# A change to a kernel

A Trainium2 kernel in raw Bass. Each change is traced through the code before it is run; then its result is given, and at the end why.

## The inputs

From the reference program:

~~~python
D_MODEL = 1024
BATCH = 1
SEQ = 256
DEPTH = 1
HEAD_DIM = 64
W_BR = D_MODEL // 2
N_BRANCH = 3
H_A = W_BR // HEAD_DIM
MOBA_BLOCK = 256
MOBA_TOPK = 3
MOBA_QCHUNK = 32
DIL_PAIRS = ((128, 1), (512, 4), (2048, 16))
N_DIL = len(DIL_PAIRS)
H_B = W_BR // HEAD_DIM
DIL_QCHUNK = 64
H_C = W_BR // HEAD_DIM
KV_C = 2
SWA_WINDOW = 128
N_BUCKETS = 32
REL_MAX_DIST = 2048
H_TOT = H_A + N_DIL * H_B + H_C
OFF_A = 0
OFF_B = H_A
OFF_C = H_A + N_DIL * H_B
EPS = 1e-6
NEG_INF = -1e30
SPLIT_SIZES = ([W_BR] * 4
               + [N_DIL * W_BR] * 3 + [W_BR]
               + [W_BR, KV_C * HEAD_DIM, KV_C * HEAD_DIM, W_BR]
               + [N_BRANCH * D_MODEL])
C_IN = int(sum(SPLIT_SIZES))
SPLIT_POINTS = [int(v) for v in np.cumsum(SPLIT_SIZES)[:-1]]
D_MIX = D_MODEL
ATTN_HEADS = (D_MIX // 2) // HEAD_DIM
ATTN_DIM = ATTN_HEADS * HEAD_DIM
CONV_DIM = D_MIX - ATTN_DIM
CONV_K = 3
IDX_HEADS = 8
IDX_DIM = 64
IDX_SCALE = (IDX_DIM ** -0.5) * (IDX_HEADS ** -0.5)
def setup_inputs(seed=0):
    out = dict(first_inputs(seed))
    for name, value in second_inputs(seed + 1).items():
        if name != "x":
            out[name + "_2"] = value
    return out
def setup_inputs(seed=0):
    import zlib
    import numpy as np
    out = dict(_drawn_inputs(seed))
    spreads = {}
    factors = {'ln_g': 3.984,
     'qk_g': 5.259,
     'sinks': 56.136,
     'norm1_g_2': 8.825,
     'q_norm_g_2': 64.0,
     'k_norm_g_2': 64.0,
     'kidx_norm_g_2': 48.888,
     'norm2_g_2': 8.0,
     'w_router_2': 3.931,
     'router_bias_2': 8.0,
     'w1_2': 3.971,
     'w3_2': 3.718,
     'w2_2': 3.7,
     'ws1_2': 3.541,
     'ws3_2': 3.36,
     'ws2_2': 3.353}
    for name, (base, spread) in spreads.items():
        noise = np.random.default_rng([zlib.crc32(name.encode()), seed]).standard_normal(out[name].shape)
        drawn = base * np.exp(spread * noise) if base else spread * noise
        out[name] = __import__('jax').numpy.asarray(drawn.astype(out[name].dtype))
    for name, factor in factors.items():
        out[name] = (out[name] * factor).astype(out[name].dtype)
    return out
~~~

## The kernel

This version passes the check below. Parts that the changes do not touch are left out, as marked.

~~~python
import math
import numpy as np
import concourse.bass as bass
from concourse import mybir
from contextlib import ExitStack
F32 = mybir.dt.float32
F32R = mybir.dt.float32r
I32 = mybir.dt.int32
ALU = mybir.AluOpType
ACT = mybir.ActivationFunctionType
AX = mybir.AxisListType
P = 128
TOK = 256
NT = TOK // P
DM = 1024
KT = DM // P
HD = 64
# ... lines 18 to 31 left out
CH = 512
# ... lines 33 to 36 left out
CHUNKS = (
# ... lines 38 to 67 left out
        for hf in range(2):
# ... lines 69 to 132 left out
        it = next((queue[k][0] for k in order if queue[k] and ready(queue[k][0]) <= now), None)
# ... lines 134 to 144 left out
        if it[0] in ("flip", "value"):
            us *= len(units_of(it[1]))
        if it[0] in ("score", "score_rest"):
# ... lines 148 to 150 left out
        if it[0] in ("turn", "turn_branch", "ada_out"):
# ... lines 152 to 162 left out
    for it in steps:
        if it[0] in SPLIT_OF and (SPLIT_OF[it[0]], it[1]) not in jobs:
            jobs.append((SPLIT_OF[it[0]], it[1]))
    s = []
    for it in steps:
        s.append(it)
        first = {("xmod", 0, 0, 1): 0, ("xlo", 0, 0, 1): 1, ("xmod", 0, 1, 0): 2, ("xlo", 0, 1, 0): 3}
        if it in first:
            s.append(("split",) + jobs[0] + (first[it],))
        if it in (("xsum", 1, 1), ("xlo", 1, 0, 1), ("value", 31)):
# ... lines 173 to 193 left out
def make_schedule():
    filled = first_block()
    s = [("start",), ("xsum", 0, 0), ("xscale", 0, 0), ("xsum", 0, 1), ("xturn", 0, 0), ("xmod", 0, 0, 0), ("xscale", 0, 1),
         ("xlo", 0, 0, 0), ("xmod", 0, 0, 1), ("xlo", 0, 0, 1), filled[0], ("xturn", 0, 1), ("xmod", 0, 1, 0), ("xlo", 0, 1, 0),
         ("xmod", 0, 1, 1), ("xlo", 0, 1, 1)] + filled[1:]
    def take(k):
        for _ in range(k):
            if groups:
                s.extend(groups.pop(0))
    s.insert(s.index(("half", "proj", len(CHUNKS) - 1, 1)) + 1, ("turn_merged", 0))
    s += [("half", "out1", 0, 0), ("turn_merged", 1), ("out1", 0, 0), ("out1", 0, 1), ("out1", 1, 0),
          ("xsum", 1, 0), ("xscale", 1, 0), ("half", "out1", 1, 1), ("xturn", 1, 0), ("xmod", 1, 0, 0), ("xlo", 1, 0, 0),
          ("out1", 1, 1), ("xsum", 1, 1), ("xmod", 1, 0, 1), ("xlo", 1, 0, 1), ("xscale", 1, 1), ("half", "proj2", 0, 0),
          ("xturn", 1, 1), ("xmod", 1, 1, 0), ("xlo", 1, 1, 0), ("xmod", 1, 1, 1), ("xlo", 1, 1, 1)]
    groups = [[("proj2", c, t)] for c in (0, 1, 2, 3, 5, 4, 6, 7) for t in range(NT)]
# ... lines 209 to 213 left out
    s.append(("turn2", 0))
# ... lines 215 to 221 left out
    s.append(("turn2", 1))
    for n in range(24, 32, 2):
        s += [("score", n), ("score", n + 1), ("score_rest", n), ("exp", n), ("score_rest", n + 1), ("exp", n + 1)]
        if n > 26:
            s += [("value", n - 4), ("value", n - 3)]
        if n > 24:
            s += [("flip", n - 2), ("flip", n - 1)]
        take(1)
    s += [("flip", 30), ("flip", 31)] + [("value", n) for n in range(28, 32)] + [("mix_conv",), ("turn_branch", 3)]
    s += [("out2", 0, 0), ("out2", 0, 1), ("out2", 1, 0), ("xsum", 2, 0), ("xscale", 2, 0), ("half", "out2", 1, 1),
          ("xturn", 2, 0), ("xmod", 2, 0, 0), ("xmod", 2, 0, 1), ("out2", 1, 1), ("xsum", 2, 1), ("route", 0), ("xscale", 2, 1),
          ("h2_turn", 0), ("xturn", 2, 1), ("xmod", 2, 1, 0), ("xmod", 2, 1, 1), ("route", 1), ("h2_turn", 1), ("router",)]
# ... lines 234 to 259 left out
RESULTS = [it[1:] if it[0] == "drain" else it for it in SCHEDULE if it[0] not in SPLIT_OF and it[0] not in ("branch", "half")]
HALVED = {it[1:] for it in SCHEDULE if it[0] == "half"}
FIRST_STEPS = {("out1", 1, 1): 6, ("out2", 1, 1): 6}
USE = {it: n for n, it in enumerate(BANKED)}
HEADS = [it[1] for it in SCHEDULE if it[0] == "score"]
UNITS = [(n, g) for n in HEADS for g in range(len(units_of(n)) if n < 24 else 1)]
UNIT = {ng: u for u, ng in enumerate(UNITS)}
N_BIAS = sum(n < 24 for n, _ in UNITS)
# ... lines 268 to 272 left out
for _it in SCHEDULE:
    if _it[0] == "turn":
        TURNS.append(_it)
    if _it[0] == "turn_branch":
# ... lines 277 to 279 left out
    if _it[0] == "xturn":
# ... lines 281 to 283 left out
    if _it[0] == "turn2":
        TURNS += [_it + (g, t) for g in TURNED_ROWS[_it[1]] for t in range(NT)]
TURN = {it: n for n, it in enumerate(TURNS)}
NORMED = [it for it in BANKED if (it[0] == "proj" and CHUNKS[it[1]][0] in ("q", "k", "kv"))
          or (it[0] == "proj2" and CHUNKS2[it[1]][0] in ("q2", "k2", "kiwi"))]
NTH_NORM = {it: n for n, it in enumerate(NORMED)}
GATED = [it for it in BANKED if it[0] == "proj" and CHUNKS[it[1]][0] == "silu"]
# ... lines 291 to 296 stand in the diff
N_LATE = 6
NV = 2 * N_EXP
NCOL = 4 * NT
MAX_WORK = N_EXP + TOK * 8 // (P + 1)
def build(nc, a, out):
    ctx = ExitStack()
    with ctx:
# ... lines 304 to 306 left out
        def S(name):
            if name not in sems:
                sems[name] = ctx.enter_context(nc.semaphore(name))
            return sems[name]
# ... lines 311 to 316 left out
        ones = sb("ones", [P, P])
# ... lines 318 to 320 left out
        g2 = sb("g2", [P, 3, HD])
# ... lines 322 to 325 left out
        mod = sb("mod_cols", [P, 4, KT])
# ... lines 327 to 331 left out
        qn = sb("qn", [P, 2, CH])
        attention = ExitStack()
        ring = sb("ring", [P, RING, 4096], F32, attention)
        w_parts = [sb(f"w_{z}", [P, KT, CH], F32R, attention) for z in ("hi", "lo")]
        a_parts = [sb(f"a_{z}", [P, KT, TOK], F32R, attention) for z in ("hi", "lo")]
        ada_acc = sb("ada_acc", [P, 2, CH], F32, attention)
        sq = sb("squares", [P, CH], F32, attention)
        L = sb("logits", [P, 2, 3, 386], F32, attention)
        PT = sb("probsT", [P, 2, 3, 384], F32, attention)
# ... lines 341 to 343 left out
        turned_x = [spare[:, 1152 + CH * r:1152 + CH * (r + 1)] for r in range(2)]
# ... lines 345 to 353 left out
        egate = sb("silu_gate", [P, CH], F32, first)
        gates = sb("branch_gates", [P, 2, CH], F32, first)
# ... lines 356 to 389 left out
        ranks = sb("ranks", [P, NT, NV], F32, routing)
# ... lines 391 to 433 left out
        bank = [ctx.enter_context(nc.psum_tensor(f"bank{i}", [P, 512], F32)) for i in range(8)]
        proj_b, score_b, flip_b, value_b, turn_b = bank[0:2], bank[2:4], bank[4:6], bank[6], bank[7]
        wide_b = [turn_b, score_b[0]]
        rows_b = [turn_b, value_b]
        acc_b, up_b, y_b = bank[0:4], bank[4:6], bank[6:8]
        hidden_b, turned_b = bank[4], bank[5]
# ... lines 440 to 485 left out
        def half_ready(eng, j, h):
            eng.wait_ge(S(f"ring_loaded_{j % RING}_{h}"), 16 * len(range(j % RING, j + 1, RING)))
# ... lines 488 to 491 left out
        def _(sp):
            d_rows = "(p k) n -> p k n"
            def load_half(j, h):
# ... lines 495 to 504 left out
                rows = slice(KT // 2 * h, KT // 2 * h + KT // 2)
                if kind in ("w_in", "w_in_2"):
                    _, c0, w, _ = {"w_in": CHUNKS, "w_in_2": CHUNKS2}[kind][arg[0]]
                    src = a[kind][0].rearrange(d_rows, k=KT)[:, rows, c0:c0 + w]
                    sp.dma_start(view(j, split_kind(kind, arg[0])[0])[:, rows, :], src).then_inc(done, 16)
# ... lines 510 to 512 left out
                elif kind in ("w_out", "w_out_2"):
                    src = a[kind][0].rearrange("(k p) n -> p k n", p=P)[:, rows, CH * arg[0]:CH * arg[0] + CH]
                    sp.dma_start(view(j, "k8")[:, rows, :], src).then_inc(done, 16)
# ... lines 516 to 623 left out
        def _(gp):
            gp.memset(half_neg[:, :], -0.5).then_inc(S("ones_set"), 1)
            gp.memset(ones[:, :], 1.0).then_inc(S("ones_set"), 1)
            gp.wait_ge(S("ones_set"), 2)
# ... lines 628 to 636 left out
            for it in RESULTS:
                if it[0] == "xsum":
                    inverse_root(2 + it[2], 1, DM, "x_squared", 2 * it[1] + it[2] + 1, "x_rstd")
                if it == ("xsum", 0, 1):
# ... lines 641 to 648 left out
                    for h in range(2):
                        gp.dma_start(qk_g[HD * h:HD * h + HD, :], a["qk_g"][0].rearrange("g d -> d g")).then_inc(small, 16)
                    gp.dma_start(sinks[:, :], a["sinks"].to_broadcast([P, 8])).then_inc(small, 16)
                    for i, name in enumerate(("q_norm_g_2", "k_norm_g_2", "kidx_norm_g_2")):
                        gp.dma_start(g2[:, i, :], a[name].to_broadcast([P, HD])).then_inc(small, 16)
# ... lines 654 to 663 left out
                if it[0] == "split" and it[1:] in POOL_PIECES:
                    _, name, arg, p = it
# ... lines 666 to 676 left out
                if it[0] == "router":
                    gp.wait_ge(S("consts_loaded"), 16)
                    gp.wait_ge(S("turned"), TURN["xturn", 2, 1, 1] + 1)
                    for t in range(NT):
                        gp.tensor_scalar(pcol[:, :, 4 * t + 2], consts[:, C_COL:C_COL + 1].to_broadcast([P, NV]),
                                         float(t * P), None, ALU.add).then_inc(S("token_columns"), 1)
# ... lines 683 to 719 left out
        def _(act):
# ... lines 721 to 727 left out
            def round_turned_x(m, t, q):
                act.wait_ge(S("turn_free"), TURN["xturn", m, t, q] + 1)
# ... lines 730 to 733 left out
            for it in RESULTS:
                if it[0] == "xsum":
                    _, m, t = it
# ... lines 737 to 743 left out
                if it[0] == "xmod" and it[1] == 2 and it[3] == 1:
                    t = it[2]
                    act.wait_ge(S("mod_ready"), 2)
                    act.wait_ge(S("turned"), TURN["xturn", 2, t, 1] + 1)
                    for b in range(4):
                        k = 4 + b
                        act.activation(xT[:, k, t * P:(t + 1) * P], score_b[0][:, b * P:(b + 1) * P], ACT.Identity,
                                       scale=mod[:, 3, k:k + 1], bias=mod[:, 2, k:k + 1]).then_inc(S("x_late"), 1)
                    act.wait_ge(S("x_late"), 4 * t + 4)
                    act.wait_ge(S("turn_free"), TURN["xturn", 2, t, 0] + 1)
# ... lines 754 to 757 left out
                if it[0] == "split":
                    _, name, arg, p = it
# ... lines 760 to 774 left out
                if it[0] in ("proj", "proj2"):
                    n = USE[it]
                    kind, _, w, dst = (CHUNKS if it[0] == "proj" else CHUNKS2)[it[1]]
                    ps = proj_b[n % 2]
                    if it in NTH_NORM:
# ... lines 780 to 784 left out
                        act.activation(sq[:, 0:w], ps[:, 0:w], ACT.Square).then_inc(S("squared"), 1)
# ... lines 786 to 788 left out
                        if kind in ("q", "k"):
                            act.activation(qn[:, m % 2, :], ps[:, :], ACT.Copy).then_inc(S("rows_copied"), 1)
                        elif kind == "kv":
                            act.activation(qn[:, m % 2, 256:384], ps[:, 0:128], ACT.Copy).then_inc(S("rows_copied"), 1)
                            act.activation(V[:, t, 2048:2176], ps[:, 128:256], ACT.Copy).then_inc(S("v_copied"), 1)
                        else:
# ... lines 795 to 797 left out
                            if kind == "kiwi":
                                act.activation(wi[:, t, :], ps[:, 64:72], ACT.Copy).then_inc(S("wi_ready"), 1)
# ... lines 800 to 805 left out
                    if kind in ("v", "v2", "xc"):
# ... lines 807 to 810 left out
                        act.activation(o, ps[:, :], ACT.Copy).then_inc(S(f"bank_free_{n % 2}"), 1)
                    if kind in ("silu", "gate"):
# ... lines 813 to 819 left out
                        else:
# ... lines 821 to 823 left out
                            act.activation(egate[:, :], ps[:, :], ACT.Tanh, scale=0.5).then_inc(S("gate_tanh"), 1)
                if it[0] == "turn":
                    k = TURN[it]
                    kind, _, _, dst = CHUNKS[it[1]]
# ... lines 828 to 886 left out
                if it[0] == "flip":
# ... lines 888 to 890 left out
                    for g in range(ng):
# ... lines 892 to 895 left out
                        act.activation(probsT_of(n)[:, g, :], flip_b[u % 2][:, 0:384], ACT.Copy).then_inc(S("probsT"), 1)
                if it[0] == "h2_turn":
                    t = it[1]
                    for q in range(2):
                        act.wait_ge(S("h2_turned"), 2 * t + q + 1)
                        act.activation(h2[:, t, q * CH:(q + 1) * CH], bank[2 * t + q][:, :], ACT.Copy).then_inc(S("h2_copied"), 1)
# ... lines 902 to 927 left out
            with act.Fori(0, -(-MAX_WORK // BODY)) as m4, act.If(n_work > m4 * BODY):
                for r in range(BODY):
                    i = m4 * BODY + r
                    with act.If(n_work > i):
# ... lines 932 to 940 left out
                        act.activation(hs[:, 0, :], hidden_b[:, 0:ED], ACT.Silu).then_inc(S("silu_done"), 1)
# ... lines 942 to 953 left out
        def _(dve):
# ... lines 955 to 963 left out
            for it in RESULTS:
                kind0 = it[0]
                if kind0 == "xscale":
                    _, m, t = it
# ... lines 968 to 971 left out
                    if t:
                        dve.wait_ge(S("turned"), TURN["xturn", m, 0, 1] + 1)
                    dve.wait_ge(S("x_rstd"), 2 * m + t + 1)
                    dve.tensor_scalar(xn, (x if m else G)[:, t, :], rstd[:, 2 + t, 0:1], None, ALU.mult).then_inc(S("x_scaled"), 1)
                if kind0 == "xmod" and (it[1], it[3]) != (2, 1):
                    _, m, t, q = it
# ... lines 978 to 981 left out
                    dve.wait_ge(S("turned"), TURN["xturn", m, t, q] + 1)
# ... lines 983 to 997 left out
                if kind0 == "xlo":
                    _, m, t, q = it
                    dve.wait_ge(S("a_hi"), 8 * m + 2 * t + q + 1)
                    sl = (slice(None), slice(4 * q, 4 * q + 4), slice(t * P, (t + 1) * P))
                    dve.tensor_tensor(a_parts[1][sl], turned_x[q].rearrange("p (b n) -> p b n", b=4),
                                      a_parts[0][sl].bitcast(F32), ALU.subtract).then_inc(S("a_lo"), 1)
# ... lines 1004 to 1018 left out
                if kind0 == "split" and it[1:] not in POOL_PIECES:
                    _, name, arg, p = it
# ... lines 1021 to 1040 left out
                if it == ("turn_branch", 3):
                    for t in range(NT):
                        dve.wait_ge(S("a_hi"), 14 + t + 1)
                        sl = (slice(None), slice(WK, 2 * WK), slice(t * P, (t + 1) * P))
                        dve.tensor_tensor(a_parts[1][sl], turn_b[:, :].rearrange("p (b n) -> p b n", b=4),
                                          a_parts[0][sl].bitcast(F32), ALU.subtract).then_inc(S("turn_free"), 1)
                if kind0 == "scale_rows":
                    m, t = NTH_NORM[it[1:]], it[3]
                    kind, _, _, dst = (CHUNKS if it[1] == "proj" else CHUNKS2)[it[2]]
# ... lines 1050 to 1069 left out
                if kind0 in ("proj", "proj2"):
                    n, t = USE[it], it[2]
                    kind, _, w, dst = (CHUNKS if kind0 == "proj" else CHUNKS2)[it[1]]
                    ps = proj_b[n % 2]
# ... lines 1074 to 1084 left out
                    elif kind == "qi":
                        dve.wait_ge(S("bank_full"), n + 1)
                        dve.tensor_copy(R[:, t, dst:dst + 8, :], ps[:, :].rearrange("p (h d) -> p h d", d=HD))\
                           .then_inc(free, 1)
                    elif kind == "gate":
                        pass
                    elif kind == "silu":
                        dve.wait_ge(S("gate_tanh"), NTH_GATE[it] + 1)
                        if dst == 2:
                            dve.wait_ge(S("turned"), TURN["turn_branch", 0, t] + 1)
                        dve.scalar_tensor_tensor(out=O[:, dst % 2, t, :], in0=egate[:, :], scalar=1.0, in1=ps[:, :],
                                                 op0=ALU.add, op1=ALU.mult).then_inc(free, 1)
                    else:
                        v = ps[:, :].rearrange("p (c n) -> p c n", c=2)
                        dve.wait_ge(S("bank_full"), n + 1)
                        if kind == "cg":
                            bank_taken(dve, USE["proj2", it[1] - 1, t])
# ... lines 1102 to 1105 left out
                        else:
                            bank_taken(dve, USE["proj2", it[1] - 1, t])
                            dve.wait_ge(S("late_loaded"), 16 * N_LATE)
                            dve.wait_ge(S("u_pad"), 1)
                            for c in range(2):
# ... lines 1111 to 1114 left out
                                elif t:
# ... lines 1116 to 1126 left out
                if kind0 == "branch":
                    _, i, hf, t = it
                    n = USE[it]
                    g0 = G[:, t, hf * CH:hf * CH + CH]
# ... lines 1131 to 1141 left out
                if kind0 == "out1":
                    _, hf, t = it
                    n = USE[it]
                    o = x[:, t, hf * CH:hf * CH + CH]
# ... lines 1146 to 1148 left out
                if kind0 == "out2":
                    _, hf, t = it
                    n = USE[it]
                    o = x[:, t, hf * CH:hf * CH + CH]
                    tmp = qn[:, n % 2, :]
                    dve.wait_ge(S("bank_full"), n + 1)
                    dve.tensor_tensor(tmp, proj_b[n % 2][:, :], gate_bc[:, 0, hf * CH:hf * CH + CH], ALU.mult)\
# ... lines 1156 to 1158 left out
                if kind0 == "ada":
                    _, c, k = it
# ... lines 1161 to 1173 left out
                if kind0 == "ada_out":
# ... lines 1175 to 1179 left out
                    if s in (2, 5):
                        o = gate_bc[:, s // 3, hf * CH:(hf + 1) * CH]
                        dve.tensor_tensor(o, o, turn_b[:, :], ALU.add).then_inc(S("turn_free"), 1)
# ... lines 1183 to 1189 stand in the diff
                    n = it[1]
                    i = HEADS.index(n)
                    ng = len(units_of(n)) if n < 24 else 1
                    sink = 1 if 16 <= n < 24 else 0
                    buf = logits_of(n)
                    for g in range(0 if kind0 == "score" else 2, min(2, ng) if kind0 == "score" else ng):
                        u = UNIT[n, g]
                        prior = prior_of(n)
                        if prior is not None and g == 0:
# ... lines 1199 to 1207 left out
                        ps = score_b[u % 2]
                        dve.tensor_tensor(buf[:, g, 0:P], ps[:, 0:P], add[0], ALU.add).then_inc(S("logits_half"), 1)
                        dve.tensor_tensor(buf[:, g, P + 1:3 * P + 1], ps[:, P:3 * P], add[1], ALU.add)\
# ... lines 1211 to 1225 left out
                if kind0 == "flip":
                    i = HEADS.index(it[1])
                    dve.wait_ge(S("probs"), 2 * i + 2)
                    if i >= 8:
                        dve.wait_ge(S("valued"), 2 * i - 14)
                    dve.reciprocal(rden[:, i % 8, :], den[:, i % 8, :]).then_inc(S("rden_ready"), 1)
                if kind0 == "value":
# ... lines 1233 to 1235 left out
                    for t in range(NT):
                        dve.wait_ge(S("value_product"), 2 * i + 2)
                        ps = value_of(n, t)
                        if n < 24:
                            o = O[:, n // 8 % 2, t, HD * (n % 8):HD * (n % 8) + HD]
                            if n % 8 == 0 and t == 0:
                                c = [k for k, ch in enumerate(CHUNKS) if ch[0] == "silu"][n // 8]
                                bank_taken(dve, USE["proj", c, 1])
                            dve.scalar_tensor_tensor(out=o, in0=ps, scalar=rden[:, i % 8, t:t + 1], in1=o,
                                                     op0=ALU.mult, op1=ALU.mult).then_inc(S("valued"), 1)
                        else:
                            o = O2[:, t, HD * (n - 24):HD * (n - 24) + HD]
                            dve.tensor_scalar(o, ps, rden[:, i % 8, t:t + 1], None, ALU.mult).then_inc(S("valued"), 1)
                if kind0 == "angles":
# ... lines 1250 to 1260 left out
                    c2 = float(np.float32(np.floor((2 * math.pi - c1) * 2 ** 20) / 2 ** 20))
# ... lines 1262 to 1271 left out
                if kind0 == "rope":
# ... lines 1273 to 1275 left out
                    dve.wait_ge(S("normed"), NTH_NORM["proj2", (1, 3)[it[1]], 1] + 1)
                    if it[1] == 0:
                        for t in range(NT):
                            bank_taken(dve, USE["proj2", 0, t])
# ... lines 1280 to 1321 left out
                if kind0 == "router":
                    dve.wait_ge(S("router_product"), NT)
                    z = value_b[:, 0:NT * N_EXP].rearrange("p (t e) -> p t e", t=NT)
                    dve.tensor_scalar(rarg[:, 0], z, 0.0, None, ALU.min).then_inc(S("router_args"), 1)
# ... lines 1326 to 1352 left out
                    for t in range(NT):
                        chain(dve.tensor_tensor(ranks[:, t, :], y_b[0][:, NV * t:NV * t + NV],
                                                consts[:, C_THR_ROW:C_THR_ROW + NV], ALU.subtract))
                        chain(dve.tensor_tensor(ranks[:, t, :], ranks[:, t, :], taken[:, t, :], ALU.mult))
                        dve.tensor_scalar(ranks[:, t, :], ranks[:, t, :], -FAR, None, ALU.add)\
                           .then_inc(S("ranks_ready"), 1)
                    dve.wait_ge(S("places_counted"), 1)
                    chain(dve.tensor_copy(place[:, :], y_b[1][:, 0:1]))
# ... lines 1361 to 1365 left out
                    for t in range(NT):
# ... lines 1367 to 1370 left out
                        chain(dve.tensor_copy(pcol[:, :, 4 * t + 3], ranks[:, t, :]))
                    dve.wait_ge(S("ranks_turned"), 1)
                    dve.tensor_copy(prow[:, :], y_b[0][:, 0:TOK]).then_inc(S("rows_turned"), 1)
                    dve.wait_ge(S("list_product"), 1)
                    dve.tensor_copy(work[0:1, 1:1 + 2 * NV], y_b[1][0:1, 0:2 * NV]).then_inc(S("work_ready"), 1)
                    dve.tensor_copy(work[0:1, 0:1], y_b[1][0:1, 2 * NV:2 * NV + 1]).then_inc(S("work_ready"), 1)
            def take_tokens(i, r):
                dve.wait_ge(S("tokens_product"), i + 1)
                dve.tensor_reduce(gcol[:, r, :], hidden_b[:, 0:2], AX.X, ALU.add).then_inc(S("gates_ready"), 1)
                dve.tensor_copy(tok[:, r, :], hidden_b[:, 2:3]).then_inc(S("tokens_ready"), 1)
            def rest_of_rows(i):
                for q in range(2):
                    dve.wait_ge(S(f"x_hi_ready_{q}"), i + 1)
                    sl = slice(4 * q, 4 * q + 4)
                    dve.tensor_tensor(xe_lo[:, sl, :], y_b[q][:, :].rearrange("p (b n) -> p b n", b=4),
# ... lines 1386 to 1405 left out
            with dve.Fori(0, -(-MAX_WORK // BODY)) as m4, dve.If(n_work > m4 * BODY):
                for r in range(BODY):
                    i = m4 * BODY + r
                    with dve.If(n_work > i):
# ... lines 1410 to 1417 left out
                        dve.tensor_tensor(he, hs[:, 0, :], hidden_b[:, ED:2 * ED], ALU.mult).then_inc(S("h_done"), 1)
                        rest_of_rows(i + 1)
                        dve.wait_ge(S("h_hi_ready"), i + 1)
                        dve.tensor_tensor(h_lo[:, :, :], turned_b[:, 0:ED].rearrange("p (f n) -> p f n", f=FT),
# ... lines 1422 to 1425 left out
                        for hf in range(2):
                            dve.wait_ge(S(f"y_hi_{hf}"), i + 1)
                            c = slice(hf * CH, (hf + 1) * CH)
                            dve.scalar_tensor_tensor(out=y_lo[:, c], in0=y_b[hf][:, :], scalar=gcol[:, r, 0:1],
# ... lines 1430 to 1432 left out
            for t in range(NT):
                for hf in range(2):
                    tmp = qn[:, hf, :]
                    o = x[:, t, hf * CH:hf * CH + CH]
                    dve.tensor_tensor(tmp, acc_b[2 * t + hf][:, :], gate_bc[:, 1, hf * CH:hf * CH + CH], ALU.mult)\
# ... lines 1438 to 1441 left out
        def _(pe):
# ... lines 1443 to 1447 left out
                if k >= 1 and (n == 0 or k >= 2):
                    pe.wait_ge(S("turn_free"), k if n == 0 else k - 1)
            def use_bank(n):
# ... lines 1451 to 1461 stand in the diff
                    for q in range(2):
                        wide_bank(TURN[it + (q,)], 2 * t + q)
                        for b in range(4):
# ... lines 1465 to 1471 left out
                if kind0 in SPLIT_OF or kind0 == "half":
                    first_half, it = kind0 == "half", it[1:] if kind0 == "half" else it
# ... lines 1474 to 1476 left out
                    m = SPLITS.index((name, arg))
                    kind, w = split_kind(name, arg)
                    begins = first_half or it not in HALVED
# ... lines 1480 to 1485 stand in the diff
                        if kind0 == "out2":
                            pe.wait_ge(S("a_lo"), 10)
                            pe.wait_ge(S("turn_free"), TURN["turn_branch", 3, 1] + 1)
                    conv = kind0 == "proj2" and CHUNKS2[arg][0] in ("xc", "cg", "bg")
                    for q in range(2 if conv else 1):
                        ct = 2 * t + q
                        for k in ks:
                            if (name, arg) in (SPLITS[0], ("w_in_2", 0)) and k % 4 == 0:
                                pe.wait_ge(S("a_lo"), (0 if kind0 == "proj" else 4) + 2 * t + k // 4 + 1)
                            if t == 0 and q == 0 and k % 2 == 0:
                                low_part_ready(pe, m, k // 2)
                            for z, (za, zw) in enumerate(PASSES):
                                start, stop = (k == 0 and z == 0), (k == KT - 1 and z == 2)
                                if conv:
# ... lines 1500 to 1507 stand in the diff
                        mm.then_inc(S("bank_full"), 1)
                    if first_half:
                        continue
# ... lines 1511 to 1516 stand in the diff
                        job_ready(pe, j)
                        pe.wait_ge(S("turn_free"), TURN["turn_branch", i, 1] + 1)
                    wv = view(j, "k4")
                    for k in range(WK):
                        mm = pe.matmul(ps[:, :], OT[:, k, t * P:(t + 1) * P], wv[:, k, hf * CH:hf * CH + CH],
                                       start=(k == 0), stop=(k == WK - 1))
                    mm.then_inc(S("bank_full"), 1)
                if kind0 == "turn":
                    _, c, t = it
                    k = TURN[it]
                    m = NTH_NORM["proj", c, t]
# ... lines 1528 to 1530 left out
                    for b in range(nb):
                        mm = pe.transpose(turn_b[:, b * P:(b + 1) * P], qn[:, m % 2, b * P:(b + 1) * P], ident)
                    mm.then_inc(S("turned"), 1)
                if kind0 == "turn_branch":
# ... lines 1535 to 1540 stand in the diff
                            mm = pe.transpose(turn_b[:, b * P:(b + 1) * P], src, ident)
                        mm.then_inc(S("turned"), 1)
                if kind0 == "turn_merged":
                    t = it[1]
# ... lines 1545 to 1549 left out
                            k = 4 * q + b
                            mm = pe.transpose(wide_b[q][:, b * P:(b + 1) * P], G[:, t, k * P:(k + 1) * P], ident)
                        mm.then_inc(S("turned"), 1)
                if kind0 == "turn2":
# ... lines 1554 to 1559 stand in the diff
                                mm = pe.transpose(rows_b[t][:, b * P:(b + 1) * P],
                                                  R[:, t, r0:r0 + 2, :].rearrange("p h d -> p (h d)"), ident)
                            mm.then_inc(S("turned"), 1)
                if kind0 == "ada_out":
                    c = it[1]
                    s, hf = c // 2, c % 2
                    pe.wait_ge(S("ada_summed"), c + 1)
                    turn_bank(TURN[it])
                    acc = ada_acc[:, c % 2, :]
                    if s in (2, 5):
# ... lines 1570 to 1576 stand in the diff
                    n = it[1]
                    ng = len(units_of(n)) if n < 24 else 1
                    for g in range(0 if kind0 == "score" else 2, min(2, ng) if kind0 == "score" else ng):
                        u = UNIT[n, g]
                        if u >= 2:
                            pe.wait_ge(S("logits"), u - 1)
                        if n < 24:
                            qp, kp, half, _, _ = units_of(n)[g]
                            q, kk = qT[HD * half:HD * half + HD, qp, :], kT[HD * half:HD * half + HD, kp, :]
# ... lines 1586 to 1588 left out
                        else:
                            h = n - 24
                            half = h % 2
                            q, kk = T2[HD * half:HD * half + HD, h // 2, :], T2[HD * half:HD * half + HD, 4 + h // 2, :]
                            if h == 0:
                                pe.wait_ge(S("relu_done"), 8)
                                pe.wait_ge(S("turn_free"), TURN["turn2", 1, 1, 1] + 1)
                        ps = score_b[u % 2]
                        pe.matmul(ps[:, 0:P], q[:, 0:P], kk[:, 0:P], start=True, stop=True)
                        pe.matmul(ps[:, P:3 * P], q[:, P:2 * P], kk, start=True, stop=True).then_inc(S("scored"), 1)
                if kind0 == "index":
                    h = it[1]
                    half = h % 2
                    if h == 0:
                        pe.wait_ge(S("turn_free"), TURN["turn2", 0, 3, 1] + 1)
# ... lines 1604 to 1606 left out
                    q, kk = T2[HD * half:HD * half + HD, 8 + h // 2, :], T2[HD * half:HD * half + HD, 12, :]
                    ps = score_b[h % 2]
                    pe.matmul(ps[:, 0:P], q[:, 0:P], kk[:, 0:P], start=True, stop=True)
                    pe.matmul(ps[:, P:3 * P], q[:, P:2 * P], kk, start=True, stop=True).then_inc(S("index_product"), 1)
                if kind0 == "flip":
                    n = it[1]
                    i = HEADS.index(n)
# ... lines 1614 to 1619 stand in the diff
                            mm = pe.transpose(flip_b[u % 2][:, b * P:(b + 1) * P], logits_of(n)[:, g, lo:lo + P], ident)
                        mm.then_inc(S("flipped"), 1)
                if kind0 == "value":
                    n = it[1]
                    i = HEADS.index(n)
                    ng = len(units_of(n)) if n < 24 else 1
                    pe.wait_ge(S("probsT"), UNIT[n, ng - 1] + 1)
                    if n in (0, 8, 16):
                        c = {0: 2, 8: 12, 16: 15}[n]
                        bank_taken(pe, USE["proj", c, 1])
                    if n == 0:
                        pe.wait_ge(S("rel_ready"), 1)
                    if n == 24:
                        bank_taken(pe, USE["proj2", 4, 1])
                    if i >= 1:
                        pe.wait_ge(S("valued"), 2 * i if n < 25 else 2 * i - 2)
                    if n == 25:
                        pe.wait_ge(S("turn_free"), TURN["turn2", 1, 1, 1] + 1)
                    for t in range(NT):
                        o = value_of(n, t)
                        parts = [(g, kb) for g in range(ng) for kb in range(t + 1)]
                        for z, (g, kb) in enumerate(parts):
                            v = V[:, kb, units_of(n)[g][3]:units_of(n)[g][3] + HD] if n < 24 \
                                else V2[:, kb, HD * (n - 24):HD * (n - 24) + HD]
                            lo = 0 if t == 0 else P + P * kb
                            mm = pe.matmul(o, probsT_of(n)[:, g, lo:lo + P], v, start=(z == 0), stop=(z == len(parts) - 1))
# ... lines 1646 to 1651 stand in the diff
                        mm = pe.matmul(value_b[:, N_EXP * t:N_EXP * t + N_EXP], xT[:, k, t * P:(t + 1) * P], w_router[:, k, :],
                                       start=(k == 0), stop=(k == KT - 1))
                    mm.then_inc(S("router_product"), 1)
                if kind0 == "h2_turn":
                    t = it[1]
                    for q in range(2):
                        if t == 0:
                            bank_taken(pe, USE["out2", 1, q])
# ... lines 1660 to 1669 left out
            def down(w2, f, first_of_all):
                for t in range(NT):
                    for hf in range(2):
                        mm = pe.matmul(acc_b[2 * t + hf][:, :], hT[:, f, t * P:(t + 1) * P], w2[:, f, hf * CH:hf * CH + CH],
                                       start=first_of_all, stop=False, skip_group_check=True)
# ... lines 1675 to 1685 stand in the diff
            pe.matmul(y_b[0][:, NV:2 * NV], tri, taken[:, 1, :], start=False, stop=True)
            for t in range(NT):
                mm = pe.matmul(y_b[0][:, 2 * NV:2 * NV + 1], taken[:, t, :], ones[:, 0:1], start=(t == 0), stop=(t == 1))
# ... lines 1689 to 1693 left out
            pe.matmul(y_b[1][:, 0:1], tri, used[:, :], start=True, stop=True).then_inc(S("places_counted"), 1)
            up(wv, 0, 1, range(2, 6))
            pe.wait_ge(S("ranks_ready"), NT)
            for t in range(NT):
                mm = pe.transpose(y_b[0][:, t * P:(t + 1) * P], ranks[:, t, :], ident)
            mm.then_inc(S("ranks_turned"), 1)
            pe.wait_ge(S("order_ready"), 1)
            pe.matmul(y_b[1][0:1, 0:NV], consts[:, C_EXP:C_EXP + 1], order[:, :], start=True, stop=True)
            pe.matmul(y_b[1][0:1, NV:2 * NV], consts[:, C_COL:C_COL + 1], order[:, :], start=True, stop=True)
            pe.matmul(y_b[1][0:1, 2 * NV:2 * NV + 1], used[:, :], ones[:, 0:1], start=True, stop=True)\
              .then_inc(S("list_product"), 1)
            def find_tokens(i, r):
                pe.wait_ge(S("pick_ready"), NT * i + NT)
                for t in range(NT):
                    mm = pe.matmul(hidden_b[:, 0:4], pick[:, r % 2, t, :], col4[:, r, 4 * t:4 * t + 4],
                                   start=(t == 0), stop=(t == 1))
                mm.then_inc(S("tokens_product"), 1)
            def turn_rows(r, loads):
                pe.wait_ge(S(f"rows_gathered_{r}"), 16 * loads)
                for q in range(2):
                    for b in range(4):
                        k = 4 * q + b
                        mm = pe.transpose(y_b[q][:, b * P:(b + 1) * P], xg[:, r % 2, k * P:(k + 1) * P], ident)
                    mm.then_inc(S(f"rows_turned_in_{q}"), 1)
            def scatter(hf, n):
                pe.wait_ge(S(f"y_lo_{hf}"), n)
                for t in range(NT):
                    for part in (y_hi, y_lo):
                        mm = pe.matmul(acc_b[2 * t + hf][:, :], put[:, t * P:(t + 1) * P],
                                       part[:, hf * CH:hf * CH + CH], start=False, stop=False, skip_group_check=True)
                return mm
            DOWN_PASSES = [(f, 0, z) for f in range(FT) for z in range(2)] + [(f, 1, 0) for f in range(FT)]
            def expert_block(i, r, nxt_loads):
                nxt = (r + 1) % BODY
                pe.wait_ge(S("tokens_ready"), i + 2)
                for k in range(KT):
# ... lines 1730 to 1732 left out
                    for n, (zx, zw) in enumerate(PASSES):
                        mm = pe.matmul(hidden_b[:, :], (xe_hi, xe_lo)[zx][:, k, :],
                                       (up_hi, up_lo)[zw][:, r % 2, k].rearrange("p m n -> p (m n)"),
# ... lines 1736 to 1746 left out
                for f in range(FT):
                    mm = pe.transpose(turned_b[:, f * P:(f + 1) * P], he[:, f:ED:FT], ident)
# ... lines 1749 to 1754 left out
                for hf in range(2):
                    pe.wait_ge(S(f"x_lo_ready_{hf}"), i + 2)
                    for n, (f, zh, zw) in enumerate(DOWN_PASSES):
                        if hf == 0 and n == 2 * FT:
                            pe.wait_ge(S("h_lo_ready"), i + 1)
                        mm = pe.matmul(y_b[hf][:, :], (h_hi, h_lo)[zh][:, f, :],
                                       (down_hi, down_lo)[zw][:, f, hf * CH:hf * CH + CH],
                                       start=(n == 0), stop=(n == len(DOWN_PASSES) - 1))
                    mm.then_inc(S(f"down_{hf}"), 1)
            up(wv, 0, 1, range(6, KT))
# ... lines 1765 to 1770 stand in the diff
            job_ready(pe, j)
            pe.wait_ge(S("h2_copied"), 2 * NT)
            pe.wait_ge(S("work_ready"), 2)
# ... lines 1774 to 1782 left out
            expert_block(0, 0, 1)
            with pe.Fori(0, -(-(MAX_WORK - 1) // BODY)) as m4, pe.If(n_work > m4 * BODY + 1):
                for b in range(BODY):
# ... lines 1786 to 1791 stand in the diff
            mm.then_inc(S("block_done"), 1)
            pe.matmul(y_b[0][0:1, 0:1], ones[:, 0:1], ones[:, 0:1], start=True, stop=True).then_inc(S("experts_summed"), 1)
def rel_bucket(dist):
    dist = np.maximum(dist, 0)
# ... lines 1796 to 1825 left out
def kernel(**inputs):
# ... lines 1827 to 1832 left out
    for name, value in given.items():
        v = np.ascontiguousarray(value)
# ... lines 1835 to 1840 left out
~~~

## The check

Each version is built for the chip and then run in the instruction-level simulator with its race detector on. The run must end, and the outputs must be finite and agree with the reference within bounds. A version can fail by a data race, a semaphore race, a deadlock, NaN or inf, wrong values, a read of memory that it has not written, or a refusal by the build. The simulator fills memory that was never written with NaN and refuses most reads of bytes that still belong to an earlier tile.

## Change 1, to the kernel above

~~~diff
--- before.py
+++ after.py
@@ -291,6 +291,10 @@
 NTH_GATE = {it: n for n, it in enumerate(GATED)}
 SIGMOIDS = [it for it in BANKED if it[0] == "proj" and CHUNKS[it[1]][0] == "gate"]
 BRANCHED = [it for it in BANKED if it[0] == "branch"]
+KEEP_BUSY = {("start",): 16, ("half", "proj", 0, 0): 9, ("half", "proj", 0, 1): 4, ("proj", 0, 0): 9, ("flip", 15, 2): 5,
+             ("turn_branch", 2): 6, ("xturn", 1, 0): 4, ("xturn", 1, 1): 15, ("proj2", 0, 0): 4, ("turn2", 0, 3, 0): 7,
+             ("turn2", 1): 10, ("value", 31): 8, ("turn_branch", 3, 1): 17, ("out2", 0, 0): 4, ("route", 0): 4,
+             ("route", 1): 5, ("ranks",): 7, ("tokens", 0): 5, ("last_put",): 22}
 BODY = 4
 UP, DOWN = 2 * KT * ED, FT * DM
 N_SMALL = 15
@@ -1183,7 +1187,7 @@
                     else:
                         m = {0: 0, 1: 1, 3: 2, 4: 3}[s]
                         rows = slice(HD * hf, HD * hf + HD)
-                        dve.scalar_tensor_tensor(out=mod[rows, m, :], in0=turn_b[rows, 0:KT], scalar=float(s in (1, 4)),
+                        dve.scalar_tensor_tensor(out=mod[rows, m, :], in0=turn_b[rows, 0:CH:HD], scalar=float(s in (1, 4)),
                                                  in1=b_ada[rows, s, :], op0=ALU.add, op1=ALU.add)\
                            .then_inc(S("turn_free"), 1)
                 if kind0 in ("score", "score_rest"):
@@ -1451,11 +1455,21 @@
                 if n >= 2:
                     bank_taken(pe, n - 2)
                 return proj_b[n % 2]
+            begun = 0
+            def keep_busy(it, ps=None):
+                count = KEEP_BUSY.get(it, 0)
+                if count and ps is None:
+                    ps = use_bank(begun)
+                for _ in range(count):
+                    pe.matmul(ps[:, 0:P], ones[:, :], ones[:, :], start=True, stop=True)
             for it in SCHEDULE:
                 kind0 = it[0]
                 if kind0 == "start":
+                    pe.wait_ge(S("ones_set"), 2)
+                    keep_busy(it)
                     pe.wait_ge(S("consts_loaded"), 16)
-                    pe.wait_ge(S("ones_set"), 2)
+                elif kind0 != "route":
+                    keep_busy(it)
                 if kind0 == "xturn":
                     _, m, t = it
                     pe.wait_ge(S("x_scaled"), 2 * m + t + 1)
@@ -1480,6 +1494,7 @@
                     cut = FIRST_STEPS.get(it, KT // 2)
                     ks = range(KT) if it not in HALVED else range(cut) if first_half else range(cut, KT)
                     ps = use_bank(n) if begins else proj_b[n % 2]
+                    begun = n + 1
                     if kind0 == "out1" and arg == 0:
                         pe.wait_ge(S("turn_free"), TURN["turn_merged", t, 1] + 1)
                     if begins and t == 0 and arg == 0:
@@ -1500,8 +1515,9 @@
                                     mm = pe.matmul(ps[:, q * TOK:(q + 1) * TOK], w_parts[zw][:, k, ct * P:(ct + 1) * P],
                                                    a_parts[za][:, k, :], start=start, stop=stop)
                                 else:
-                                    mm = pe.matmul(ps[:, 0:w], a_parts[za][:, k, t * P:(t + 1) * P],
-                                                   w_parts[zw][:, k, 0:w], start=start, stop=stop)
+                                    wide = max(w, 3 * HD)
+                                    mm = pe.matmul(ps[:, 0:wide], a_parts[za][:, k, t * P:(t + 1) * P],
+                                                   w_parts[zw][:, k, 0:wide], start=start, stop=stop)
                             if t == 1 and q == int(conv) and k % 2 and k < KT - 1:
                                 mm.then_inc(S("w_used"), 1)
                     if not first_half:
@@ -1511,6 +1527,7 @@
                 if kind0 == "branch":
                     n = USE[it]
                     ps = use_bank(n)
+                    begun = n + 1
                     _, i, hf, t = it
                     j = JOB["w_branch", i]
                     if hf == 0 and t == 0:
@@ -1535,6 +1552,7 @@
                     i = it[1]
                     pe.wait_ge(S("valued"), 2 * (8 * i + 8))
                     for t in range(NT):
+                        keep_busy(it + (t,))
                         turn_bank(TURN[it + (t,)])
                         for b in range(4):
                             src = O[:, i % 2, t, b * P:(b + 1) * P] if i < 3 else O2[:, t, b * P:(b + 1) * P]
@@ -1554,6 +1572,7 @@
                     pe.wait_ge(S("rows_ready"), NT * (it[1] + 1))
                     for z, g in enumerate(TURNED_ROWS[it[1]]):
                         for t in range(NT):
+                            keep_busy(it + (g, t))
                             wide_bank(TURN[it + (g, t)], 2 * z + t)
                             for b in range(4 if g < 3 else 1):
                                 r0 = 8 * g + 2 * b
@@ -1570,7 +1589,7 @@
                         mm = pe.matmul(turn_b[:, :], ones[:, :], acc, start=True, stop=True)
                     else:
                         for k in range(KT):
-                            mm = pe.matmul(turn_b[HD * hf:HD * hf + HD, k:k + 1], acc[:, k:CH:KT], ones[:, 0:1],
+                            mm = pe.matmul(turn_b[HD * hf:HD * hf + HD, HD * k:HD * k + HD], acc[:, k:CH:KT], ones[:, 0:HD],
                                            start=True, stop=True)
                     mm.then_inc(S("turned"), 1)
                 if kind0 in ("score", "score_rest"):
@@ -1614,6 +1633,7 @@
                     for g in range(len(units_of(n)) if n < 24 else 1):
                         u = UNIT[n, g]
                         pe.wait_ge(S("probs"), 2 * i + 2)
+                        keep_busy(it + (g,))
                         if u >= 2:
                             pe.wait_ge(S("probsT"), u - 1)
                         for b, lo in enumerate((0, P + 1, 2 * P + 1)):
@@ -1646,6 +1666,8 @@
                         mm.then_inc(S("value_product"), 1)
                 if kind0 == "route":
                     t = it[1]
+                    pe.wait_ge(S("probsT"), len(UNITS))
+                    keep_busy(it, flip_b[1])
                     pe.wait_ge(S("turn_free"), TURN["xturn", 2, t, 1] + 1)
                     pe.wait_ge(S("late_loaded"), 16 * N_LATE)
                     for k in range(KT):
@@ -1675,11 +1697,11 @@
                 return mm
             j = JOB["shared_up",]
             job_ready(pe, j)
-            pe.wait_ge(S("probsT"), len(UNITS))
             wv = view(j, "up")
             up(wv, 0, 0, range(0, 6))
+            pe.wait_ge(S("valued"), 64)
+            keep_busy(("ranks",), y_b[0])
             pe.wait_ge(S("taken_ready"), 2)
-            pe.wait_ge(S("valued"), 64)
             tri = consts[:, C_TRI:C_TRI + P]
             pe.matmul(y_b[0][:, 0:NV], tri, taken[:, 0, :], start=True, stop=True)
             pe.matmul(y_b[0][:, NV:2 * NV], ones[:, :], taken[:, 0, :], start=True, stop=False)
@@ -1765,6 +1787,7 @@
             up(wv, 1, 0, range(KT))
             up(wv, 1, 1, range(0, 5))
             pe.wait_ge(S("shared_h_0"), 1)
+            keep_busy(("tokens", 0), hidden_b)
             find_tokens(0, 0)
             up(wv, 1, 1, range(5, KT))
             j = JOB["shared_down",]
@@ -1786,6 +1809,7 @@
                     i = m4 * BODY + (b + 1)
                     with pe.If(n_work > i):
                         expert_block(i, (b + 1) % BODY, m4 + 1 + (b + 2) // BODY)
+            keep_busy(("last_put",), turned_b)
             pe.wait_ge(S("put_ready"), n_work)
             for hf in range(2):
                 mm = scatter(hf, n_work)
~~~

### Trace

1. Hunks in order.
 - `KEEP_BUSY` maps schedule keys to counts of dummy matmuls.
 - DVE `mod` now reads `turn_b[rows, 0:CH:HD]`.
 - PE gains `begun` and `keep_busy`; the `ones_set` wait moves before `consts_loaded`.
 - `begun = n + 1` is set after each `use_bank(n)` of projections and branches.
 - Narrow projections widen to `max(w, 192)` columns.
 - turn_branch, turn2 and flip call `keep_busy` inside their loops.
 - The ada product becomes 64 columns per k.
 - `route` waits `probsT >= len(UNITS)` and runs dummies in `flip_b[1]`.
 - The `probsT` wait leaves the shared up part; `valued >= 64` moves up, and dummies in `y_b[0]` precede `taken_ready`.
 - Dummies go to `hidden_b` before `find_tokens(0, 0)` and to `turned_b` before `put_ready`.

2. Do the ada layouts still agree? For k=0 PE writes columns 0:64, for k=1 64:128, for k=7 448:512, exactly one 2 KiB bank. The stationary `acc[:, k:CH:KT]` has 64 columns, so the output is 64 partitions from `HD * hf`. Each of the 64 columns repeats the same sum. DVE reads columns 0, 64, ..., 448: eight values in order k, matching `b_ada[rows, s, :]` of KT elements. Each matmul is a complete group with start set. The Trainium skill's PSUM page says that start clears bits over the bank and leaves data, so earlier k values survive. The reader still waits for `turned` and frees the bank with `turn_free`. The values are unchanged.

3. Is the first dummy input written? `pe.wait_ge(S("ones_set"), 2)` comes before `keep_busy(it)`, and `ones` is set by the second Pool memset. Both increments are needed for 2. With `begun = 0`, `use_bank(0)` needs no earlier use. Output is 128 fp32 columns in bank 0, a legal PE destination; the real group later restarts it. Closed by the moved wait.

4. Does widening read unwritten weights? A w=72 chunk (key, index key and wi) reads columns 0:192 of `w_parts`, each row of which has 512 columns. Columns 72:192 hold the previous wider chunk, whose splits PE waited for through `low_part_ready`; later overwrites of k below 6 are behind `w_used`, whose increment follows the wider matmul, and those of k = 6 and 7 behind `bank_full`. Consumers copy `ps[:, 0:64]` and `ps[:, 64:72]`. Extra columns never mix into these. The narrow chunk is not the first one, so its tail was filled; the split bodies are left out, but the prior matmuls read those columns.

5. Does a dummy in `proj_b[begun % 2]` clobber a half-open group? Take `("half", "out1", 1, 1)` followed by `("xturn", 1, 0)`. If the half has number n, `begun = n+1`; the dummy uses the opposite bank after `bank_taken(pe, n-1)`, and use n-1 is `out1 1 0`, already issued complete. The DVE consumer waits for its `bank_full`. The open bank is untouched.

6. Chunk 0 has two halves in the table. If the order is half 0 0, proj 0 0, then between them `begun` is `n + 1`, with n the use of proj 0 0, and the dummies go to the opposite bank. If it is half 0 0, half 0 1, proj 0 0, then `begun = n + 2`, and `use_bank(n + 2)` waits for use n to be drained while its `bank_full` is still to be issued: a hang. The body of `first_block` is left out, so the order cannot be read. The order of the table's keys hints at the bad order but does not prove it. This stays open as a possible hang.

7. Middle cases: `("flip", 15, 2)`, `("turn2", 1)` and `("value", 31)` use `begun` from the last projection, with banks 0 and 1. Score, flip, value and turn buffers are banks 2 to 7. `("out2", 0, 0)` has `begun` equal to its own number, so its dummy and its real group need the same release. h2_turn takes banks 0 and 1 only later. These raise no overlap.

8. `route` writes bank 5. ACT reads `flip_b[u % 2]` and increments `probsT`; waiting for `len(UNITS)` covers all those reads. The following shared up groups in banks 4 and 5 inherit this wait by PE order, so removal of the later wait loses nothing.

9. Now ranks. `y_b = bank[6:8]`, so `y_b[0]` is bank 6, and `value_b` is bank 6 too. Before the change, PE waited `taken_ready >= 2` and `valued >= 64` before any write under the name `y_b[0]`. Now only `valued >= 64` precedes `keep_busy(("ranks",), y_b[0])`. What lives in bank 6 at that time? `route` wrote `value_b[:, N_EXP * t:...]`, the router scores, and incremented `router_product`. DVE then waits `router_product >= NT`, forms `z = value_b[:, 0:NT * N_EXP]` and reads it in `dve.tensor_scalar(rarg[:, 0], z, 0.0, None, ALU.min)`.

10. Does `valued` order that read? Its 64 increments are 32 heads times two token tiles, all from value steps, which precede `router` in DVE order. So it can be met before DVE reads z. The dummies write columns 0:128 of bank 6, 22-style bursts elsewhere, here 7 times, overlapping z from column 0.

11. Does another wait save it? Correction to step 10's count aside: 7 matmuls here. PE's printed path from route 1 is h2_turn 1, `job_ready`, then `up(wv, 0, 0, range(0, 6))` into bank 4. None names `router_args` or another increment after z is read. Lines 1660 to 1669 and the body of `up` are partly left out. The first sign that DVE finished with z is `taken_ready`, which now stands below the dummies. Even disjoint columns would collide: the skill's PSUM page treats a PE write and a VectorE read of one bank and quadrant as a collision.

12. `hidden_b` dummies follow `shared_h_0 >= 1`, the same guard as the `find_tokens` write to bank 4. `turned_b` dummies follow the last expert block, in which PE already waited `h_lo_ready`, after DVE's read of `turned_b`. Both hold.

13. Weighing: the unordered write to bank 6 against DVE's read of the router scores rests on printed lines. Should the detector not stop it, the scores could become 128.0, changing the routing. The possible hang of step 6 would be met earlier, but needs an unseen order. The forecast is a data race at the ranks dummies.

Verdict before the run: it fails with a data race (chance of passing: 21 in 100).

### Result

The version failed with a data race.

~~~text
PsumBankConflict: PSUM bank conflict (core 0): PE WRITE(bank6) and the earlier DVE READ(bank6) both use PSUM bank 6, partitions 0-31, and nothing orders them: the earlier instruction is DVE instruction #789 and engine PE is only synchronized with DVE instructions through #788.
Prior Instruction I-4643 : DVE TensorScalarPtr wait:S[router_product]>=2 out=[dt.float32@rarg_set:[[256, 128], [1, 128]]] in=[dt.float32@bank6_set:[[512, 128], [1, 128]], 0] op0=AluOpType.min reverse0=False op1=AluOpType.bypass reverse1=False apply_transpose=False is_tensor_scalar_addr=False is_scalar_tensor_tensor=False is_tensor_tensor_scan=False negate_second_output=False  update:S[router_args]++1
Current Instruction I-8295 :  PE Matmult wait:S[valued]>=64 out=[dt.float32@bank6_set:[[512, 128], [1, 128]]] in=[dt.float32@ones_set:[[128, 128], [1, 128]], dt.float32@ones_set:[[128, 128], [1, 128]]] start_tensor_calc=True stop_tensor_calc=True tile_size=(128, 128) tile_position=(0, 0) 
~~~

## Trying a fix

Steps 9 to 11 found it: bank 6 is both `value_b` and `y_b[0]`. Prior I-4643, DVE's read of `z`, waits `router_product` and updates `router_args`; current I-8295, the first ranks dummy, waits only `valued` >= 64. The dummies need a bank with no pending DVE reader; bank 5 needs no new wait before them.

~~~diff
--- before.py
+++ after.py
@@ -1701,5 +1701,5 @@
             up(wv, 0, 0, range(0, 6))
             pe.wait_ge(S("valued"), 64)
-            keep_busy(("ranks",), y_b[0])
+            keep_busy(("ranks",), flip_b[1])
             pe.wait_ge(S("taken_ready"), 2)
             tri = consts[:, C_TRI:C_TRI + P]
~~~

The seven dummies leave bank 6; its first write after the router product in `route` again follows `taken_ready` and `valued`. Bank 5 took the route dummies after `probsT` reached `len(UNITS)`, and h2_turn uses banks 0 to 3. The risk is the left-out body of `up`: its open group for 0, 0 is likely in bank 4, and bank 5 likely starts later with its own start. The `hidden_b` and `turned_b` dummies come later and could show a hidden fault, though their guards look sound. Passing is likely. Chance of passing: 84 in 100.

The patched version passed the check.

The patch cures the fault: the seven dummies stay in place in bank 5, no wait is added, and PE's first write to bank 6 after the router product in `route` again follows `taken_ready`. The forecast guessed at the left-out body of `up`; the pass agrees with that guess but does not show the body, and the patched version was not run on a chip. Putting the `taken_ready` wait above the dummies would also restore the order, but the dummies would then no longer run ahead of that wait; this was not run. The other hunks were not tested alone.

## Why change 1 failed

The deciding rule is the message's, and the Trainium skill's PSUM page agrees: a TensorE write and a VectorE read on one bank and quadrant at once raise `PSUM_COLLISION`, and the reader mostly gets wrong data. Nothing orders the pair on a chip either; whether the timing coincides there is not run. Before the change, `pe.wait_ge(S("taken_ready"), 2)` stood above the first write made under the name `y_b[0]`.

The trace in hindsight. The forecast of a data race was right, by the real cause; steps 9 to 11 decided it.

Step 11 is false in "The first sign that DVE finished with z is `taken_ready`": DVE's reads of `z` themselves increment `router_args`, and it has finished with `z` only after the last of them. `taken_ready` is only the first printed PE wait that follows them. Step 11 also met left-out lines 1660 to 1669; the message confirms that they bring no ordering.

Step 6 left a possible hang open for want of `first_block`. The patched version keeps those dummies and ended, so that doubt is settled for the simulator.

Step 4 rested on left-out split bodies and on a left-out copy of `ps[:, 0:64]`; the pass supports it. Its list "key, index key and wi" is one entry too long: 72 columns are the 64 of the index key and the 8 of `wi`, and the key chunk is the separate kind `k2`.

To carry over. When dummy PE work is put into a PSUM bank, list every name of that bank and the last read or write of it by each other engine, and check that the new write is ordered after each of these accesses, not merely after an earlier instruction on the same engine. Check too that no accumulation group of PE is open in that bank.
